# Moving the mixer's q/k/index-q, gMLP and merged-output transposes from TensorE to 16-bit-plane DMA transposes

A Trainium2 kernel in Tile, reviewed for correctness before it was run.

## The reference

~~~python
import jax, jax.numpy as jnp
from jax import lax
import numpy as np
D_MODEL = 1024
BATCH = 1
SEQ = 256
DEPTH = 2
D_FF = 2816
CHUNK = 128
A_GROUPS = 4
A_GROUP_CH = 128
A_HALF = A_GROUPS * A_GROUP_CH
N_HEADS = 8
HEAD_DIM = 64
ATT_W = N_HEADS * HEAD_DIM
IDX_HEADS = 8
IDX_DIM = 64
TOPK_MAX = 256
Q_BLOCK = 128
ROPE_THETA = 10000.0
EPS = 1e-6
SPLIT_SIZES = (A_HALF, A_HALF, ATT_W, ATT_W, ATT_W, IDX_HEADS * IDX_DIM, IDX_DIM, IDX_HEADS, D_MODEL, D_MODEL)
SPLIT_POINTS = tuple(int(v) for v in np.cumsum(SPLIT_SIZES)[:-1])
N_IN = int(sum(SPLIT_SIZES))
kernel_name = "hybrid_gmlp_dsa_macaron"
def _rms_norm(x, g):
    xf = x.astype(jnp.float32)
    y = xf * lax.rsqrt(jnp.mean(xf * xf, axis=-1, keepdims=True) + EPS)
    return (y * g.astype(jnp.float32)).astype(x.dtype)
def _layer_norm(x, g, b):
    xf = x.astype(jnp.float32)
    mu = jnp.mean(xf, axis=-1, keepdims=True)
    var = jnp.mean(jnp.square(xf - mu), axis=-1, keepdims=True)
    y = (xf - mu) * lax.rsqrt(var + EPS)
    return (y * g.astype(jnp.float32) + b.astype(jnp.float32)).astype(x.dtype)
def _swiglu(h, w_gu, w_down):
    gate, up = jnp.split(h @ w_gu, 2, axis=-1)
    return (jax.nn.silu(gate) * up) @ w_down
def _rope(x, pos):
    d = x.shape[-1]
    inv = ROPE_THETA ** (-jnp.arange(0, d, 2, dtype=jnp.float32) / d)
    ang = pos.astype(jnp.float32)[:, None] * inv[None, :]
    cos = jnp.cos(ang)[None, :, None, :].astype(x.dtype)
    sin = jnp.sin(ang)[None, :, None, :].astype(x.dtype)
    x1, x2 = x[..., : d // 2], x[..., d // 2:]
    return jnp.concatenate([x1 * cos - x2 * sin, x2 * cos + x1 * sin], axis=-1)
def _gmlp_spatial(u, v, ln_g, ln_b, w_s, b_s):
    B, T, _ = u.shape
    u = jax.nn.gelu(u)
    v = _layer_norm(jax.nn.gelu(v), ln_g, ln_b)
    vb = v.reshape(B, T // CHUNK, CHUNK, A_GROUPS, A_GROUP_CH)
    mask = jnp.tril(jnp.ones((CHUNK, CHUNK), dtype=bool))
    ws = jnp.where(mask[None], w_s, jnp.zeros((), w_s.dtype))
    mixed = jnp.einsum('gts,bnsgc->bntgc', ws, vb) + b_s.T[:, :, None]
    return u * mixed.reshape(B, T, A_HALF)
def _dsa_attention(q, k, v, q_idx, k_idx, w_idx):
    B, T, H, Dh = q.shape
    L = k.shape[1]
    topk = min(TOPK_MAX, L // 4)
    nb = T // Q_BLOCK
    idx_scale = (IDX_DIM ** -0.5) * (IDX_HEADS ** -0.5)
    att_scale = HEAD_DIM ** -0.5
    kpos = jnp.arange(L, dtype=jnp.int32)
    qpos = jnp.arange(T, dtype=jnp.int32).reshape(nb, Q_BLOCK)
    gather = jax.vmap(lambda a, i: a[i])
    def to_blocks(a):
        return a.reshape((B, nb, Q_BLOCK) + a.shape[2:]).swapaxes(0, 1)
    def one_block(args):
        qb, qib, wb, pb = args
        logits = jnp.einsum('bqhd,bsd->bqhs', qib, k_idx).astype(jnp.float32)
        score = jnp.einsum('bqhs,bqh->bqs', jax.nn.relu(logits), wb.astype(jnp.float32)) * idx_scale
        causal = kpos[None, :] <= pb[:, None]
        score = jnp.where(causal[None], score, -jnp.inf)
        _, sel = lax.top_k(score, topk)
        k_sel = gather(k, sel)
        v_sel = gather(v, sel)
        s = jnp.einsum('bqhd,bqkhd->bhqk', qb, k_sel).astype(jnp.float32) * att_scale
        valid = sel <= pb[None, :, None]
        s = jnp.where(valid[:, None], s, -jnp.inf)
        p = jax.nn.softmax(s, axis=-1).astype(v.dtype)
        return jnp.einsum('bhqk,bqkhd->bqhd', p, v_sel)
    out = lax.map(one_block, (to_blocks(q), to_blocks(q_idx), to_blocks(w_idx), qpos))
    return out.swapaxes(0, 1).reshape(B, T, H * Dh)
def _hybrid_mixer(h, w_in, b_gate, gmlp_ln_g, gmlp_ln_b, gmlp_w_s, gmlp_b_s, w_pa, w_pb, w_out):
    B, T, _ = h.shape
    proj = h @ w_in
    u, va, q, k, v, qi, ki, wi, g_a, g_b = jnp.split(proj, SPLIT_POINTS, axis=-1)
    pos = jnp.arange(T, dtype=jnp.int32)
    y_a = _gmlp_spatial(u, va, gmlp_ln_g, gmlp_ln_b, gmlp_w_s, gmlp_b_s) @ w_pa
    q = _rope(q.reshape(B, T, N_HEADS, HEAD_DIM), pos)
    k = _rope(k.reshape(B, T, N_HEADS, HEAD_DIM), pos)
    v = v.reshape(B, T, N_HEADS, HEAD_DIM)
    qi = _rope(qi.reshape(B, T, IDX_HEADS, IDX_DIM), pos)
    ki = _rope(ki[:, :, None, :], pos)[:, :, 0, :]
    y_b = _dsa_attention(q, k, v, qi, ki, wi) @ w_pb
    gates = jax.nn.sigmoid(jnp.concatenate([g_a, g_b], axis=-1) + b_gate)
    gate_a, gate_b = jnp.split(gates, 2, axis=-1)
    return (gate_a * y_a + gate_b * y_b) @ w_out
def setup_inputs(seed: int = 0) -> dict:
    key = jax.random.key(seed)
    ks = jax.random.split(key, 20)
    f32 = jnp.float32
    def nrm(k, shape, scale):
        return jax.random.normal(k, shape, f32) * scale
    def gain(k, shape):
        return 1.0 + 0.05 * jax.random.normal(k, shape, f32)
    return {
        "x": jax.random.normal(ks[0], (BATCH, SEQ, D_MODEL), f32),
        "ffn1_norm": gain(ks[1], (DEPTH, D_MODEL)),
        "ffn1_w_gu": nrm(ks[2], (DEPTH, D_MODEL, 2 * D_FF), D_MODEL ** -0.5),
        "ffn1_w_down": nrm(ks[3], (DEPTH, D_FF, D_MODEL), D_FF ** -0.5),
        "mix_norm": gain(ks[4], (DEPTH, D_MODEL)),
        "w_in": nrm(ks[5], (DEPTH, D_MODEL, N_IN), D_MODEL ** -0.5),
        "b_gate": nrm(ks[6], (DEPTH, 2 * D_MODEL), 0.02),
        "gmlp_ln_g": gain(ks[7], (DEPTH, A_HALF)),
        "gmlp_ln_b": nrm(ks[8], (DEPTH, A_HALF), 0.02),
        "gmlp_w_s": nrm(ks[9], (DEPTH, A_GROUPS, CHUNK, CHUNK), 0.5 * CHUNK ** -0.5),
        "gmlp_b_s": 1.0 + 0.1 * jax.random.normal(ks[10], (DEPTH, A_GROUPS, CHUNK), f32),
        "w_pa": nrm(ks[11], (DEPTH, A_HALF, D_MODEL), A_HALF ** -0.5),
        "w_pb": nrm(ks[12], (DEPTH, ATT_W, D_MODEL), ATT_W ** -0.5),
        "w_out": nrm(ks[13], (DEPTH, D_MODEL, D_MODEL), D_MODEL ** -0.5),
        "ffn2_norm": gain(ks[14], (DEPTH, D_MODEL)),
        "ffn2_w_gu": nrm(ks[15], (DEPTH, D_MODEL, 2 * D_FF), D_MODEL ** -0.5),
        "ffn2_w_down": nrm(ks[16], (DEPTH, D_FF, D_MODEL), D_FF ** -0.5),
        "final_norm": gain(ks[17], (D_MODEL,)),
    }
def reference(x, ffn1_norm, ffn1_w_gu, ffn1_w_down, mix_norm, w_in, b_gate, gmlp_ln_g, gmlp_ln_b,
              gmlp_w_s, gmlp_b_s, w_pa, w_pb, w_out, ffn2_norm, ffn2_w_gu, ffn2_w_down, final_norm):
    for l in range(DEPTH):
        x = x + 0.5 * _swiglu(_rms_norm(x, ffn1_norm[l]), ffn1_w_gu[l], ffn1_w_down[l])
        x = x + _hybrid_mixer(_rms_norm(x, mix_norm[l]), w_in[l], b_gate[l], gmlp_ln_g[l], gmlp_ln_b[l],
                              gmlp_w_s[l], gmlp_b_s[l], w_pa[l], w_pb[l], w_out[l])
        x = x + 0.5 * _swiglu(_rms_norm(x, ffn2_norm[l]), ffn2_w_gu[l], ffn2_w_down[l])
    return _rms_norm(x, final_norm)
_drawn_inputs = setup_inputs
def setup_inputs(seed=0):
    import zlib
    import numpy as np
    out = dict(_drawn_inputs(seed))
    spreads = {}
    factors = {'b_gate': 8.0, 'gmlp_ln_g': 5.261, 'gmlp_ln_b': 8.0}
    for name, (base, spread) in spreads.items():
        noise = np.random.default_rng([zlib.crc32(name.encode()), seed]).standard_normal(out[name].shape)
        drawn = base * np.exp(spread * noise) if base else spread * noise
        out[name] = __import__('jax').numpy.asarray(drawn.astype(out[name].dtype))
    for name, factor in factors.items():
        out[name] = (out[name] * factor).astype(out[name].dtype)
    return out
~~~

## The kernel before

This version passed the check below.

~~~python
from contextlib import ExitStack
import numpy as np
import concourse.bass as bass
import concourse.tile as tile
from concourse import mybir
from concourse.masks import make_identity
from concourse._compat import with_exitstack
F32 = mybir.dt.float32
F32R = mybir.dt.float32r
I32 = mybir.dt.int32
U16 = mybir.dt.uint16
AF = mybir.ActivationFunctionType
OP = mybir.AluOpType
AX = mybir.AxisListType
ET = mybir.EngineType
PSUM = bass.MemoryType.PSUM
P = 128
T = 256
D = 1024
DEPTH = 2
DFF = 2816
FC = DFF // 256
NH = 8
HD = 64
TOPK = 64
GW = 424
EPS = 1e-6
SC_FILL = -3.0e38
SC_TAKEN = -3.4e38
NEG = -1.0e30
RSQRT_GUESS = float(0x5F3759DF - 2 ** 31 - 2 ** 22)
IDX_SCALE = float(np.float32(64 ** -0.5) * np.float32(8 ** -0.5))
WARM = 38
XLOAD = 5
RAW_BUFS = 4
SPL_BUFS = 6
CONST_PAD = 416
@with_exitstack
def hybrid_kernel(ctx: ExitStack, tc: tile.TileContext, a: dict, out: bass.AP):
    nc = tc.nc
    V, S, G, PE = nc.vector, nc.scalar, nc.gpsimd, nc.tensor
    const = ctx.enter_context(tc.tile_pool(name="const", bufs=1))
    wraw = ctx.enter_context(tc.tile_pool(name="wraw", bufs=RAW_BUFS))
    wspl = ctx.enter_context(tc.tile_pool(name="wspl", bufs=SPL_BUFS))
    keep = ctx.enter_context(tc.tile_pool(name="keep", bufs=1))
    work = ctx.enter_context(tc.tile_pool(name="work", bufs=2))
    small = ctx.enter_context(tc.tile_pool(name="small", bufs=2))
    psum = ctx.enter_context(tc.tile_pool(name="psum", bufs=2, space=PSUM))
    def bank(tag, bufs):
        return psum.tile([P, 512], F32, name=tag, tag=tag, bufs=bufs)
    X = [keep.tile([P, D], F32, name=f"x{t}") for t in range(2)]
    specs = []
    for l in range(DEPTH):
        def ffn(f):
            def gu(j):
                for q in range(4):
                    specs.append((a[f"gu{f}"][l, j, q], 2, 512))
            def dn(j):
                for kk in range(2):
                    specs.append((a[f"dn{f}"][l, 2 * j + kk], 1, 1024))
            for j in range(FC):
                gu(j)
                if j:
                    dn(j - 1)
            dn(FC - 1)
        ffn(1)
        for kind, c in PROJ:
            for q in range(4):
                if kind == "w":
                    specs.append((a["win"][l, c, q], 2, 512))
                else:
                    specs.append((a["wg"][l, c, q], 2, GW))
        for k in range(4):
            specs.append((a["pa"][l, k], 1, 1024))
        for k in range(4):
            specs.append((a["pb"][l, k], 1, 1024))
        for k in range(8):
            specs.append((a["wo"][l, k], 1, 1024))
        ffn(2)
    load = nc.sync.dma_start
    raws, wts = {}, {}
    state = {"dma": 0, "split": 0, "use": 0}
    def issue_dma():
        n = state["dma"]
        if n >= len(specs):
            return
        src, k, w = specs[n]
        r = wraw.tile([P, 1024], F32, name="raw", tag="raw")
        if n == 0:
            for b in range(k):
                load(r[:, b * w:(b + 1) * w], src[:, b * w:(b + 1) * w])
            load(xt[:, 2:4], a["xt"][:, 2:4])
        else:
            load(r[:, :k * w], src)
        if n == 1:
            load(xt[:, 4:], a["xt"][:, 4:])
        if n == XLOAD:
            for t in range(2):
                load(X[t], a["x"][t])
        raws[n] = r
        state["dma"] = n + 1
    def issue_split(before=None):
        n = state["split"]
        if n >= len(specs):
            return
        while state["dma"] <= n:
            issue_dma()
        _, k, w = specs[n]
        r = raws.pop(n)
        hi = wspl.tile([P, 1024], F32R, name="hi", tag="hi")
        lo = wspl.tile([P, 1024], F32R, name="lo", tag="lo")
        m = k * w
        for b in range(2):
            c = slice(b * m // 2, (b + 1) * m // 2)
            if before is not None:
                before(b)
            S.copy(hi[:, c], r[:, c])
            V.tensor_tensor(lo[:, c], r[:, c], hi[:, c].bitcast(F32), OP.subtract)
        wts[n] = (hi[:, :m].rearrange("p (k w) -> p k w", k=k),
                  lo[:, :m].rearrange("p (k w) -> p k w", k=k))
        state["split"] = n + 1
        issue_dma()
    def take(count):
        n = state["use"]
        state["use"] = n + count
        while state["split"] < n + count:
            issue_split()
        return list(range(n, n + count))
    def done(n):
        wts.pop(n)
        issue_split()
    xt = keep.tile([P, 8, T], F32, name="xt", tag="gg")
    warm = const.tile([P, P], mybir.dt.bfloat16, name="warm")
    V.memset(warm, 0.0)
    table = const.tile([P, 1], F32, name="table")
    gains = const.tile([P, 3 * DEPTH, 8], F32, name="gains")
    nc.scalar.dma_start(gains, a["gains"])
    nc.scalar.dma_start(xt[:, :2], a["xt"][:, :2])
    const.tile([P, CONST_PAD // 4], F32, name="pad")
    ident = const.tile([P, P], F32, name="ident")
    make_identity(nc, ident)
    cs = const.tile([P, 2, 2, HD], F32, name="cs")
    def bcast(dst, src):
        load(dst, bass.AP(tensor=src.tensor, offset=src.offset, ap=[[0, P]] + [list(x) for x in src.ap]))
    def rsqrt(dst, v, scale, eng, plus=None):
        h = small.tile([P, 1], F32, name="rs_h", tag="rs_h")
        if plus is None:
            eng.tensor_scalar(h, v, 0.5 * scale, 0.5 * EPS, op0=OP.mult, op1=OP.add)
        else:
            eng.tensor_scalar(h, v, plus, 0.5 * scale, op0=OP.add, op1=OP.mult)
        sh = small.tile([P, 1], I32, name="rs_s", tag="rs_s")
        V.tensor_scalar(sh, h.bitcast(I32), 1, None, op0=OP.logical_shift_right)
        y = small.tile([P, 1], F32, name="rs_y", tag="rs_y")
        eng.tensor_scalar(y.bitcast(I32), sh, -1.0, RSQRT_GUESS, op0=OP.mult, op1=OP.add)
        u = small.tile([P, 1], F32, name="rs_u", tag="rs_u")
        for i in range(3):
            to = dst if i == 2 else y
            if eng is V:
                V.scalar_tensor_tensor(u, y, h, y, op0=OP.mult, op1=OP.mult)
                V.scalar_tensor_tensor(to, u, 1.5, y, op0=OP.subtract, op1=OP.mult)
            else:
                eng.tensor_scalar(u, y, y, h, op0=OP.mult, op1=OP.mult)
                eng.tensor_scalar(to, u, 1.5, y, op0=OP.subtract, op1=OP.mult)
    rstd = [None, None]
    xhi, xlo = [None, None], [None, None]
    def stats(t, eng=None):
        junk = work.tile([P, D], mybir.dt.bfloat16, name="junk", tag="junk", bufs=1)
        ss = small.tile([P, 1], F32, name="ss", tag="ss")
        S.activation(junk, X[t], AF.Square, accum_out=ss)
        rstd[t] = small.tile([P, 1], F32, name="rstd", tag="rstd", bufs=4)
        rsqrt(rstd[t], ss, 1.0 / D, eng or G)
    def new_xT(t):
        xhi[t] = keep.tile([P, 8, P], F32R, name=f"xhi{t}", tag=f"xhi{t}")
        xlo[t] = keep.tile([P, 8, P], F32R, name=f"xlo{t}", tag=f"xlo{t}")
    def xT_trans(t, h, src, tr=None):
        tr = tr or bank("tr", 2)
        for i in range(4):
            PE.transpose(tr[:, i * P:(i + 1) * P], src[:, h * 512 + i * P:h * 512 + (i + 1) * P], ident)
        return tr
    def xT_split(t, k, tr, gain, parts=(0, 1)):
        g = gains[:, gain, k:k + 1]
        split_gain(t, k, tr[:, (k % 4) * P:(k % 4 + 1) * P], g, parts)
    def split_gain(t, k, v, g, parts=(0, 1)):
        if 0 in parts:
            S.activation(xhi[t][:, k, :], v, AF.Copy, scale=g)
        if 1 in parts:
            V.scalar_tensor_tensor(xlo[t][:, k, :], v, g, xhi[t][:, k, :].bitcast(F32),
                                   op0=OP.mult, op1=OP.subtract)
    def xT_half(t, h, src, gain):
        tr = xT_trans(t, h, src)
        if gain is None:
            v = tr.rearrange("p (k q) -> p k q", k=4)
            S.copy(xhi[t][:, 4 * h:4 * h + 4, :], v)
            V.tensor_tensor(xlo[t][:, 4 * h:4 * h + 4, :], v,
                            xhi[t][:, 4 * h:4 * h + 4, :].bitcast(F32), OP.subtract)
            return
        for part in range(2):
            for k in range(4 * h, 4 * h + 4):
                xT_split(t, k, tr, gain, (part,))
    def mm3(dst, shi, slo, whi, wlo, start, stop, between=None):
        for n, (a1, b1) in enumerate(((shi, whi), (shi, wlo), (slo, whi))):
            PE.matmul(dst, a1, b1, start=start and n == 0, stop=stop and n == 2)
            if between is not None:
                between()
    hooks, steps = [], []
    def step():
        while steps:
            try:
                next(steps[0])
                return
            except StopIteration:
                steps.pop(0)
    def run_hooks():
        todo = hooks[:]
        hooks.clear()
        for f in todo:
            f()
    def proj(tiles, t, w, last, mid=True):
        ps = bank("acc", 2)
        for q, n in enumerate(tiles):
            whi, wlo = wts[n]
            for kk in range(2):
                k = 2 * q + kk
                mm3(ps[:, :w], xhi[t][:, k, :], xlo[t][:, k, :], whi[:, kk, :], wlo[:, kk, :],
                    k == 0, k == 7, step)
            if last:
                done(n)
            if q == 2 and mid:
                run_hooks()
        return ps
    def ffn_sub(l, f, gain_next, first=None, ahead=None, final=None):
        acc = [[None, None], [None, None]]
        hT = {}
        def h_evac(j, t, ps):
            sg = work.tile([P, 256], F32, name="sg", tag="sg")
            S.activation(sg, ps[:, :256], AF.Silu, scale=rstd[t])
            h = work.tile([P, 256], F32, name="h", tag="h", bufs=3)
            V.scalar_tensor_tensor(h, ps[:, 256:], rstd[t], sg, op0=OP.mult, op1=OP.mult)
            return h
        def h_split(j, t, v):
            hh = wspl.tile([P, 2, P], F32R, name="hh", tag="hh", bufs=4)
            hl = wspl.tile([P, 2, P], F32R, name="hl", tag="hl", bufs=4)
            S.copy(hh, v)
            V.tensor_tensor(hl, v, hh.bitcast(F32), OP.subtract)
            hT[j, t] = (hh, hl)
        def h_trans(j, t, h):
            tr = bank("tr", 2)
            for i in range(2):
                PE.transpose(tr[:, i * P:(i + 1) * P], h[:, i * P:(i + 1) * P], ident)
            h_split(j, t, tr[:, :256].rearrange("p (k q) -> p k q", k=2))
        def h_send(h):
            pl = work.tile([P, 2, 256], U16, name="planes", tag="sc")
            S.copy(pl, h.bitcast(U16).rearrange("p (c b) -> p b c", b=2))
            plT = work.tile([P, 4, P], U16, name="planesT", tag="wk")
            nc.sync.dma_start_transpose(plT, pl.rearrange("p b c -> p (b c)"))
            return plT
        def h_join(j, t, plT):
            w = work.tile([P, 2, P], F32, name="words", tag="rp2")
            V.tensor_copy(w.bitcast(U16).rearrange("p k (q b) -> p b k q", b=2),
                          plT.rearrange("p (b k) q -> p b k q", b=2))
            h_split(j, t, w)
        def down(j, t, tiles, last):
            hh, hl = hT[j, t]
            for n2 in range(2):
                if j == 0:
                    acc[t][n2] = bank("dn", 4)
                for kk in range(2):
                    whi, wlo = wts[tiles[kk]]
                    c = slice(n2 * 512, (n2 + 1) * 512)
                    mm3(acc[t][n2], hh[:, kk, :], hl[:, kk, :], whi[:, 0, c], wlo[:, 0, c],
                        j == 0 and kk == 0, final is not None and (j, t, n2, kk) == (FC - 3, 1, 1, 1))
            if last:
                for kk in range(2):
                    done(tiles[kk])
        for j in range(FC):
            if j == 0 and first is not None:
                p0, p1 = first()
                h0 = h_evac(j, 0, p0)
                h1 = h_evac(j, 1, p1)
            else:
                if j == FC - 3 and ahead is not None:
                    ahead()
                tiles = take(4)
                h0 = h_evac(j, 0, proj(tiles, 0, 512, False))
                if j < FC - 1:
                    s0 = h_send(h0)
                h1 = h_evac(j, 1, proj(tiles, 1, 512, True))
            if j == 0:
                if first is not None:
                    s0 = h_send(h0)
                s1 = h_send(h1)
                hooks.append(lambda s0=s0: h_join(0, 0, s0))
                hooks.append(lambda s1=s1: h_join(0, 1, s1))
                continue
            if j < FC - 1:
                s1 = h_send(h1)
                dt = take(2)
                down(j - 1, 0, dt, False)
                down(j - 1, 1, dt, True)
                h_join(j, 0, s0)
                hooks.append(lambda j=j, s1=s1: h_join(j, 1, s1))
            else:
                h_trans(j, 0, h0)
        dt = take(4)
        js = (FC - 2, FC - 1)
        if final is not None:
            final(acc, hT, dt, lambda: h_trans(FC - 1, 1, h1))
            return
        def tail(t, n2, pre=None):
            for idx, j in enumerate(js):
                hh, hl = hT[j, t]
                for kk in range(2):
                    n = dt[2 * idx + kk]
                    whi, wlo = wts[n]
                    c = slice(n2 * 512, (n2 + 1) * 512)
                    mm3(acc[t][n2], hh[:, kk, :], hl[:, kk, :], whi[:, 0, c], wlo[:, 0, c],
                        False, idx == 1 and kk == 1)
                    if t == 1 and n2 == 1:
                        done(n)
                if pre is not None and idx == 0:
                    pre()
        tail(0, 0, pre=lambda: h_trans(FC - 1, 1, h1))
        residual(0, 0, acc[0][0], 0.5)
        tail(0, 1)
        residual(0, 1, acc[0][1], 0.5)
        new_xT(0)
        tail(1, 0, pre=lambda: xT_half(0, 0, X[0], gain_next))
        residual(1, 0, acc[1][0], 0.5)
        xT_half(0, 1, X[0], gain_next)
        stats(0)
        tail(1, 1)
        residual(1, 1, acc[1][1], 0.5)
        stats(1)
        hooks.append(lambda: next_t1(gain_next))
    def next_t1(gain):
        new_xT(1)
        xT_half(1, 0, X[1], gain)
        xT_half(1, 1, X[1], gain)
    def residual(t, n2, ps, scale):
        c = slice(n2 * 512, (n2 + 1) * 512)
        V.scalar_tensor_tensor(X[t][:, c], ps, scale, X[t][:, c], op0=OP.mult, op1=OP.add)
    def mixer_loads(l):
        bs = small.tile([P, 4], F32, name="bs", tag="bs", bufs=1)
        load(bs, a["bs"][l])
        ws = work.tile([P, 4, P], F32, name="ws", tag="ws", bufs=1)
        load(ws, a["ws"][l])
        G.affine_select(ws, ws, pattern=[[0, 4], [1, P]], compare_op=OP.is_ge, fill=0.0, base=0,
                        channel_multiplier=-1)
        lng = work.tile([P, 512], F32, name="lng", tag="lng", bufs=1)
        bcast(lng, a["lng"][l])
        lnb = work.tile([P, 512], F32, name="lnb", tag="lnb", bufs=1)
        bcast(lnb, a["lnb"][l])
        def load_bias(c):
            b = small.tile([P, GW], F32, name="bias", tag="bias")
            bcast(b, a["bg"][l, c])
            return b
        return bs, ws, lng, lnb, load_bias, {0: load_bias(0)}
    def mixer(l, loads):
        bs, ws, lng, lnb, load_bias, biases = loads
        qT = keep.tile([P, 4, T], F32, name="qT", tag="qT")
        kT = keep.tile([P, 4, T], F32, name="kT", tag="kT")
        qiT = keep.tile([P, 4, T], F32, name="qiT", tag="qiT")
        kiT = keep.tile([P, T], F32, name="kiT")
        vv = keep.tile([P, 2, 512], F32, name="vv")
        uu = keep.tile([P, 2, 512], F32, name="uu")
        gg = keep.tile([P, 2, 2048], F32, name="gg", tag="gg")
        wi = small.tile([P, 2, 8], F32, name="wi", bufs=1)
        vn = [None, None]
        def rope(dst, src, t, heads, copies=1):
            w = heads * HD
            C = cs[:, t, 0, :]
            Sn = cs[:, t, 1, :]
            v = src.rearrange("p (h d) -> p h d", d=HD)
            t1 = work.tile([P, 512], F32, name="rp1", tag="rp1", bufs=1)
            t2 = work.tile([P, 512], F32, name="rp2", tag="rp2", bufs=2)
            a1 = t1[:, :w].rearrange("p (h d) -> p h d", d=HD)
            a2 = t2[:, :w].rearrange("p (h d) -> p h d", d=HD)
            V.scalar_tensor_tensor(a1, v, rstd[t], C[:, None, :].to_broadcast([P, heads, HD]),
                                   op0=OP.mult, op1=OP.mult)
            for h in range(2):
                o = slice(32 * h, 32 * h + 32)
                i = slice(32 - 32 * h, 64 - 32 * h)
                V.scalar_tensor_tensor(a2[:, :, o], v[:, :, i], rstd[t],
                                       Sn[:, None, o].to_broadcast([P, heads, 32]),
                                       op0=OP.mult, op1=OP.mult)
            if copies == 1:
                V.tensor_tensor(dst, t1[:, :w], t2[:, :w], OP.add)
            else:
                V.tensor_tensor(dst, t1[:, None, :w].to_broadcast([P, copies, w]),
                                t2[:, None, :w].to_broadcast([P, copies, w]), OP.add)
        def headsT(dst, src, t):
            tr = bank("tr", 2)
            for i in range(4):
                PE.transpose(tr[:, i * P:(i + 1) * P], src[:, i * P:(i + 1) * P], ident)
            S.copy(dst[:, :, t * P:(t + 1) * P], tr.rearrange("p (k q) -> p k q", k=4))
        def kiTrans(src, t):
            tr = bank("tr", 2)
            PE.transpose(tr[:, :P], src, ident)
            S.copy(kiT[:, t * P:(t + 1) * P], tr[:, :P])
        def gates(c, t, ps, bias):
            lo = max(0, GW * c - 72)
            hi = GW * c + 352
            o = lo - (GW * c - 72)
            V.scalar_tensor_tensor(gg[:, t, lo:hi], ps[:, o:GW], rstd[t], bias[:, o:GW],
                                   op0=OP.mult, op1=OP.add)
        sel = [None, None]
        def index_scores(t):
            n = (t + 1) * P
            banks = [bank("dn", 4) for _ in range(4 if t else 2)]
            rr = []
            for g in range(len(banks) // 2):
                per = 4 if t == 0 else 2
                for i in range(per):
                    for par in range(2):
                        pair = g * per + i
                        PE.matmul(banks[2 * g + par][:, i * n:(i + 1) * n],
                                  qiT[64 * par:64 * par + 64, pair, t * P:(t + 1) * P],
                                  kiT[64 * par:64 * par + 64, :n], start=True, stop=True)
            for b, bk in enumerate(banks):
                r = work.tile([P, 512], F32, name="rr", tag="b2", bufs=4)
                S.activation(r, bk, AF.Relu)
                rr.append(r)
            sc = work.tile([P, T], F32, name="sc", tag="sc")
            first = True
            for h in range(NH):
                pair, par = divmod(h, 2)
                per = 4 if t == 0 else 2
                g, i = divmod(pair, per)
                src = rr[2 * g + par][:, i * n:(i + 1) * n]
                if first:
                    V.tensor_scalar(sc[:, :n], src, wi[:, t, h:h + 1], None, op0=OP.mult)
                else:
                    V.scalar_tensor_tensor(sc[:, :n], src, wi[:, t, h:h + 1], sc[:, :n],
                                           op0=OP.mult, op1=OP.add)
                first = False
            V.tensor_scalar(sc[:, :n], sc[:, :n], IDX_SCALE, None, op0=OP.mult)
            wk = work.tile([P, T], F32, name="wk", tag="wk")
            G.affine_select(wk[:, :n], sc[:, :n], pattern=[[-1, n]], compare_op=OP.is_ge, fill=SC_FILL,
                            base=t * P, channel_multiplier=1)
            for r in range(TOPK // 8):
                m8 = small.tile([P, 8], F32, name="m8", tag="m8")
                V.max(m8, wk[:, :n])
                V.match_replace(wk[:, :n], m8, wk[:, :n], SC_TAKEN)
            V.tensor_scalar(wk[:, :n], wk[:, :n], -3.2e38, NEG, op0=OP.is_gt, op1=OP.mult)
            sel[t] = keep.tile([P, T], F32, name=f"sel{t}")
            G.affine_select(sel[t][:, :n], wk[:, :n], pattern=[[-1, n]], compare_op=OP.is_ge, fill=NEG,
                            base=t * P, channel_multiplier=1)
        probs = [None, None]
        rden = [None, None]
        def attn_scores(t):
            n = (t + 1) * P
            per = 4 if t == 0 else 2
            banks = [bank("dn", 4) for _ in range(8 // per)]
            for g in range(len(banks) // 2):
                for i in range(per):
                    for par in range(2):
                        pair = g * per + i
                        PE.matmul(banks[2 * g + par][:, i * n:(i + 1) * n],
                                  qT[64 * par:64 * par + 64, pair, t * P:(t + 1) * P],
                                  kT[64 * par:64 * par + 64, pair, :n], start=True, stop=True)
            pr = keep.tile([P, NH, n], F32, name=f"pr{t}")
            mx = small.tile([P, NH], F32, name="mx", tag="mx")
            den = small.tile([P, NH], F32, name="den", tag="den")
            nb = len(banks)
            for b, bk in enumerate(banks):
                g, par = divmod(b, 2)
                s = work.tile([P, per, n], F32, name="satt", tag="b2", bufs=4)
                V.scalar_tensor_tensor(s, bk.rearrange("p (h n) -> p h n", h=per), HD ** -0.5,
                                       sel[t][:, None, :n].to_broadcast([P, per, n]),
                                       op0=OP.mult, op1=OP.add)
                V.tensor_reduce(mx[:, b * per:(b + 1) * per], s, AX.X, OP.max, negate=True)
                for i in range(per):
                    e = b * per + i
                    h = 2 * (g * per + i) + par
                    S.activation(pr[:, h, :], s[:, i, :], AF.Exp, bias=mx[:, e:e + 1],
                                 accum_out=den[:, h:h + 1])
            rden[t] = small.tile([P, NH], F32, name=f"rden{t}", bufs=1)
            V.reciprocal(rden[t], den)
            probs[t] = pr
        def attn_out(t):
            pr = probs[t]
            pv = bank("dn", 4)
            jobs = [(h + i, s) for h in range(0, NH, 2) for s in range(t + 1) for i in range(2)]
            pTs = {}
            for b in range(-4, len(jobs), 4):
                if b + 4 < len(jobs):
                    tr = bank("tr", 2)
                    group = jobs[b + 4:b + 8]
                    hs = slice(group[0][0], group[-1][0] + 1)
                    V.tensor_tensor(pr[:, hs, :], pr[:, hs, :],
                                    rden[t][:, hs, None].to_broadcast([P, hs.stop - hs.start, (t + 1) * P]),
                                    OP.mult)
                    for _ in range(3):
                        yield
                    for i, (h, s) in enumerate(group):
                        PE.transpose(tr[:, i * P:(i + 1) * P], pr[:, h, s * P:(s + 1) * P], ident)
                    pTs[b + 4] = work.tile([P, 4, P], F32, name="pT", tag="b2", bufs=4)
                    S.copy(pTs[b + 4], tr.rearrange("p (k q) -> p k q", k=4))
                    for _ in range(4):
                        yield
                if b < 0:
                    continue
                pT = pTs.pop(b)
                for i, (h, s) in enumerate(jobs[b:b + 4]):
                    r = slice(h % 2 * HD, h % 2 * HD + HD)
                    PE.matmul(pv[r, h // 2 * P:(h // 2 + 1) * P], vv[:, s, h * HD:(h + 1) * HD], pT[:, i, :],
                              start=(s == 0), stop=(s == t))
                for _ in range(3):
                    yield
            new_operand("oo", t)
            split("oo", t, pv)
        opT = {}
        def new_operand(key, t):
            if t == 0:
                tags = ("qT", "kT") if key == "gm" else ("ooh", "ool")
                opT[key] = [keep.tile([P, 2, 4, P], F32R, name=f"{key}{x}", tag=tags[x])
                            for x in range(2)]
            opT[key, t] = tuple(o[:, t] for o in opT[key])
        def split(key, t, ps):
            dhi, dlo = opT[key, t]
            v = ps.rearrange("p (k q) -> p k q", k=4)
            S.copy(dhi, v)
            V.tensor_tensor(dlo, v, dhi.bitcast(F32), OP.subtract)
        def operandT(key, src, t):
            new_operand(key, t)
            tr = bank("tr", 2)
            for i in range(4):
                PE.transpose(tr[:, i * P:(i + 1) * P], src[:, i * P:(i + 1) * P], ident)
            split(key, t, tr)
        def layer_norm(t, ge):
            st = small.tile([P, 6], F32, name="bst", tag="bst")
            V.bn_stats(st, ge)
            mv = small.tile([P, 2], F32, name="bmv", tag="bmv")
            V.bn_aggr(mv, st)
            r = small.tile([P, 1], F32, name="lnr", tag="lnr")
            rsqrt(r, mv[:, 1:2], 1.0, V)
            V.scalar_tensor_tensor(ge, ge, mv[:, 0:1], lng, op0=OP.subtract, op1=OP.mult)
            if t == 0:
                both = keep.tile([P, 2, 512], F32, name="vn", tag="qiT")
                vn[0], vn[1] = both[:, 0, :], both[:, 1, :]
            V.scalar_tensor_tensor(vn[t], ge, r, lnb, op0=OP.mult, op1=OP.add)
        gm = [None, None]
        def spatial(t):
            ps = bank("dn", 4)
            for g in range(4):
                PE.matmul(ps[:, g * P:(g + 1) * P], ws[:, g, :], vn[t][:, g * P:(g + 1) * P],
                          start=True, stop=True)
            gm[t] = uu[:, t, :]
            for g in range(4):
                c = slice(g * P, (g + 1) * P)
                V.scalar_tensor_tensor(gm[t][:, c], ps[:, c], bs[:, g:g + 1], uu[:, t, c],
                                       op0=OP.add, op1=OP.mult)
        roped = {}
        def evac(kind, c, t, ps, bias):
            if kind == "g":
                if c == 0:
                    ki = work.tile([P, 2, HD], F32, name="ki", tag="ki")
                    rope(ki, ps[:, :HD], t, 1, copies=2)
                    V.tensor_scalar(wi[:, t, :], ps[:, HD:HD + 8], rstd[t], None, op0=OP.mult)
                    roped["ki", t] = ki
                    hooks.append(lambda: kiTrans(ki.rearrange("p c d -> p (c d)"), t))
                gates(c, t, ps, bias)
                return
            if c in (2, 3, 5):
                dst = {2: qT, 3: kT, 5: qiT}[c]
                r = work.tile([P, 512], F32, name="roped", tag="roped", bufs=3)
                rope(r, ps, t, NH)
                hooks.append(lambda: headsT(dst, r, t))
            elif c == 4:
                S.activation(vv[:, t, :], ps, AF.Copy, scale=rstd[t])
            elif c == 0:
                S.activation(uu[:, t, :], ps, AF.Gelu_apprx_tanh, scale=rstd[t])
                hooks.append(lambda: spatial(t))
            elif c == 1:
                ge = work.tile([P, 512], F32, name="ge", tag="ge")
                S.activation(ge, ps, AF.Gelu_apprx_tanh, scale=rstd[t])
                layer_norm(t, ge)
        after = {
            3: [lambda: index_scores(0)],
            4: [lambda: index_scores(1)],
            6: [lambda: attn_scores(0)],
            8: [lambda: attn_scores(1)],
            9: [lambda: operandT("gm", gm[0], 0)],
            10: [lambda: operandT("gm", gm[1], 1)],
        }
        for i, (kind, c) in enumerate(PROJ):
            hooks.extend(after.get(i, []))
            if i >= 9:
                steps.append(attn_out(i - 9))
            tiles = take(4)
            bias = None
            w = 512
            if kind == "g":
                w = GW
                bias = biases.pop(c)
                if c + 1 < 5:
                    biases[c + 1] = load_bias(c + 1)
            evac(kind, c, 0, proj(tiles, 0, w, False), bias)
            evac(kind, c, 1, proj(tiles, 1, w, True), bias)
        while steps:
            step()
        for t in range(2):
            S.activation(gg[:, t, :], gg[:, t, :], AF.Sigmoid)
        def outproj(key, t, n2, tiles, last, ps=None):
            ps = ps or bank("dn", 4)
            dhi, dlo = opT[key, t]
            c = slice(n2 * 512, (n2 + 1) * 512)
            for k in range(4):
                whi, wlo = wts[tiles[k]]
                mm3(ps, dhi[:, k, :], dlo[:, k, :], whi[:, 0, c], wlo[:, 0, c], k == 0, k == 3)
                if last:
                    done(tiles[k])
            return ps
        tiles = take(4)
        for t in range(2):
            for n2 in range(2):
                ps = outproj("gm", t, n2, tiles, t == 1 and n2 == 1)
                c = slice(n2 * 512, (n2 + 1) * 512)
                V.tensor_tensor(gg[:, t, c], ps, gg[:, t, c], OP.mult)
        tiles = take(4)
        def merge(t, n2, last):
            ps = outproj("oo", t, n2, tiles, last)
            c = slice(n2 * 512, (n2 + 1) * 512)
            d = slice(1024 + n2 * 512, 1024 + (n2 + 1) * 512)
            V.tensor_tensor(gg[:, t, d], ps, gg[:, t, d], OP.mult)
            V.tensor_tensor(gg[:, t, c], gg[:, t, c], gg[:, t, d], OP.add)
        merge(0, 0, False)
        merge(0, 1, False)
        new_xT(0)
        merge(1, 0, False)
        xT_half(0, 0, gg[:, 0, :], None)
        xT_half(0, 1, gg[:, 0, :], None)
        merge(1, 1, True)
        acc = [[bank("dn", 4) for _ in range(2)] for _ in range(2)]
        def wout(t, n2, ks, tiles, rel, mid=None):
            c = slice(n2 * 512, (n2 + 1) * 512)
            for k, n in zip(ks, tiles):
                whi, wlo = wts[n]
                mm3(acc[t][n2], xhi[t][:, k, :], xlo[t][:, k, :], whi[:, 0, c], wlo[:, 0, c],
                    k == 0, k == 7)
                if rel:
                    done(n)
                if mid is not None and k == ks[1]:
                    mid()
        ta = take(4)
        wout(0, 0, range(4), ta, False)
        def m1():
            new_xT(1)
            xT_half(1, 0, gg[:, 1, :], None)
            xT_half(1, 1, gg[:, 1, :], None)
        wout(0, 1, range(4), ta, False, mid=m1)
        wout(1, 0, range(4), ta, False)
        wout(1, 1, range(4), ta, True)
        tb = take(4)
        wout(0, 0, range(4, 8), tb, False)
        residual(0, 0, acc[0][0], 1.0)
        wout(0, 1, range(4, 8), tb, False)
        residual(0, 1, acc[0][1], 1.0)
        gain = 3 * l + 2
        x0 = xhi[0], xlo[0]
        new_xT(0)
        wout(1, 0, range(4, 8), tb, False, mid=lambda: xT_half(0, 0, X[0], gain))
        residual(1, 0, acc[1][0], 1.0)
        xT_half(0, 1, X[0], gain)
        stats(0)
        wout(1, 1, range(4, 8), tb, True)
        residual(1, 1, acc[1][1], 1.0)
        stats(1)
        hooks.append(lambda: next_t1(gain))
    def first():
        with tc.manual_schedule(engines={ET.PE, ET.Activation, ET.DVE}):
            S.activation(table, warm[:, :1], AF.Silu)
            wm = bank("dn", 4)
            for _ in range(WARM):
                PE.matmul(wm[:, :P], warm, warm, start=True, stop=True)
            ps = [bank("dn", 4) for _ in range(2)]
            new_xT(0)
            new_xT(1)
            for q in range(4):
                issue_dma()
                def before(b):
                    k = 2 * q + b
                    for t in range(2):
                        split_gain(t, k, xt[:, k, t * P:(t + 1) * P], gains[:, 0, k:k + 1])
                issue_split(before)
                whi, wlo = wts[q]
                for kk in range(2):
                    k = 2 * q + kk
                    for n, (x, w) in enumerate(((xhi, whi), (xlo, whi), (xhi, wlo))):
                        for t in range(2):
                            PE.matmul(ps[t], x[t][:, k, :], w[:, kk, :], start=k == 0 and n == 0,
                                      stop=k == 7 and n == 2)
        state["use"] = 4
        for q in range(4):
            done(q)
        for t in range(2):
            stats(t, V)
        load(cs, a["rope"])
        return ps
    fin = {}
    def final_load():
        fin["g"] = keep.tile([P, D], F32, name="fgain", tag="qT")
        bcast(fin["g"], a["fgain"])
    def final(acc, hT, tiles, h_last):
        o = keep.tile([P, 2, D], F32, name="o", tag="gg")
        s3 = small.tile([P, 4], F32, name="s3", tag="s3", bufs=1)
        def products(ps, t, c, start, mid=None):
            n = 0
            for idx, j in enumerate((FC - 2, FC - 1)):
                hh, hl = hT[j, t]
                for kk in range(2):
                    whi, wlo = wts[tiles[2 * idx + kk]]
                    mm3(ps, hh[:, kk, :], hl[:, kk, :], whi[:, 0, c], wlo[:, 0, c],
                        start and n == 0, n == 3)
                    n += 1
                if idx == 0 and mid is not None:
                    mid()
        def add(t, c, ps):
            V.scalar_tensor_tensor(X[t][:, c], ps, 0.5, X[t][:, c], op0=OP.mult, op1=OP.add)
        def square(c, i):
            S.activation(junk[:, c], X[1][:, c], AF.Square, accum_out=s3[:, i:i + 1])
        lo, hi, a3, a4 = slice(0, 512), slice(512, 1024), slice(512, 768), slice(768, 1024)
        products(acc[0][0], 0, lo, False, h_last)
        add(0, lo, acc[0][0])
        add(1, hi, acc[1][1])
        products(acc[0][1], 0, hi, False)
        add(0, hi, acc[0][1])
        stats(0, V)
        for c in (lo, hi):
            G.tensor_tensor(o[:, 0, c], X[0][:, c], fin["g"][:, c], OP.mult)
        products(acc[1][0], 1, lo, False)
        add(1, lo, acc[1][0])
        junk = work.tile([P, D], mybir.dt.bfloat16, name="junk", tag="junk", bufs=1)
        square(lo, 0)
        G.tensor_tensor(o[:, 1, lo], X[1][:, lo], fin["g"][:, lo], OP.mult)
        for i, c in ((1, a3), (2, a4)):
            ps = bank("acc", 2)
            products(ps[:, :256], 1, c, True)
            add(1, c, ps[:, :256])
            square(c, i)
            if i == 1:
                V.tensor_scalar(s3[:, 3:4], s3[:, 0:1], s3[:, 1:2], D * EPS, op0=OP.add, op1=OP.add)
                S.activation(o[:, 0, lo], o[:, 0, lo], AF.Copy, scale=rstd[0])
                load(out[0, :P, lo], o[:, 0, lo])
        S.activation(o[:, 0, hi], o[:, 0, hi], AF.Copy, scale=rstd[0])
        load(out[0, :P, hi], o[:, 0, hi])
        V.tensor_tensor(o[:, 1, hi], X[1][:, hi], fin["g"][:, hi], OP.mult)
        r1 = small.tile([P, 1], F32, name="rstd", tag="rstd", bufs=4)
        rsqrt(r1, s3[:, 2:3], 1.0 / D, V, s3[:, 3:4])
        S.activation(o[:, 1, lo], o[:, 1, lo], AF.Copy, scale=r1)
        nc.scalar.dma_start(out[0, P:, lo], o[:, 1, lo])
        V.tensor_scalar(o[:, 1, hi], o[:, 1, hi], r1, None, op0=OP.mult)
        load(out[0, P:, hi], o[:, 1, hi])
    for l in range(DEPTH):
        loads = []
        ffn_sub(l, 1, 3 * l + 1, None if l else first, lambda: loads.extend(mixer_loads(l)))
        mixer(l, loads)
        if l + 1 < DEPTH:
            ffn_sub(l, 2, 3 * (l + 1))
        else:
            ffn_sub(l, 2, None, ahead=final_load, final=final)
PROJ = [("g", 0), ("w", 5), ("w", 3), ("w", 2), ("w", 4), ("w", 1), ("w", 0),
        ("g", 1), ("g", 2), ("g", 3), ("g", 4)]
def _rope_tables():
    inv = (np.float32(10000.0) ** (-np.arange(0, HD, 2, dtype=np.float32) / np.float32(HD))).astype(np.float32)
    ang = np.arange(T, dtype=np.float32)[:, None] * inv[None, :]
    c, s = np.cos(ang).astype(np.float32), np.sin(ang).astype(np.float32)
    both = np.stack([np.concatenate([c, c], 1), np.concatenate([-s, s], 1)], 1)
    return np.ascontiguousarray(both.reshape(2, P, 2, HD).transpose(1, 0, 2, 3))
def _layout(i):
    L = DEPTH
    ca = np.ascontiguousarray
    r = {"x": ca(i["x"].reshape(2, P, D)),
         "xt": ca(i["x"].reshape(T, 8, P).transpose(2, 1, 0))}
    for f in (1, 2):
        g = i[f"ffn{f}_w_gu"].reshape(L, 4, 2, P, 2, FC, 256)
        r[f"gu{f}"] = ca(g.transpose(0, 5, 1, 3, 2, 4, 6)).reshape(L, FC, 4, P, 1024)
        r[f"dn{f}"] = ca(i[f"ffn{f}_w_down"].reshape(L, 22, P, 1024))
    w = i["w_in"]
    a = w[:, :, :3072].reshape(L, 4, 2, P, 6, 512)
    r["win"] = ca(a.transpose(0, 4, 1, 3, 2, 5)).reshape(L, 6, 4, P, 1024)
    a = w[:, :, 3072:].reshape(L, 4, 2, P, 5, GW)
    r["wg"] = ca(a.transpose(0, 4, 1, 3, 2, 5)).reshape(L, 5, 4, P, 2 * GW)
    bg = np.concatenate([np.zeros((L, 72), np.float32), i["b_gate"]], 1)
    r["bg"] = ca(bg.reshape(L, 5, GW))
    r["pa"] = ca(i["w_pa"].reshape(L, 4, P, 1024))
    r["pb"] = ca(i["w_pb"].reshape(L, 4, P, 1024))
    r["wo"] = ca(i["w_out"].reshape(L, 8, P, 1024))
    g = np.stack([i["ffn1_norm"], i["mix_norm"], i["ffn2_norm"]], 1).reshape(3 * L, 8, P)
    r["gains"] = ca(g.transpose(2, 0, 1))
    r["lng"] = ca(i["gmlp_ln_g"])
    r["lnb"] = ca(i["gmlp_ln_b"])
    r["ws"] = ca(i["gmlp_w_s"].transpose(0, 3, 1, 2))
    r["bs"] = ca(i["gmlp_b_s"].transpose(0, 2, 1))
    r["fgain"] = ca(i["final_norm"])
    r["rope"] = _rope_tables()
    return r
def kernel(**inputs):
    import concourse.bacc as _bacc
    from concourse.bass_utils import run_bass_kernel_spmd as _run
    nc = _bacc.Bacc("TRN2", target_bir_lowering=False, num_devices=1)
    arrays, args = {}, {}
    for name, v in _layout({k: np.asarray(v) for k, v in inputs.items()}).items():
        arrays[f"in_{name}_dram"] = v
        args[name] = nc.dram_tensor(f"in_{name}_dram", v.shape, mybir.dt.from_np(v.dtype),
                                    kind="ExternalInput").ap()
    out = nc.dram_tensor("out_0_dram", (1, T, D), F32, kind="ExternalOutput").ap()
    with tile.TileContext(nc) as tc:
        with tc.manual_schedule(engines={ET.SP}):
            hybrid_kernel(tc, args, out)
    r = _run(nc, [arrays], core_ids=[0])
    return r.results[0]["out_0_dram"]
~~~

## The change

The change generalises the FFN's existing trick (split an fp32 tile into two uint16 planes, transpose the planes by DMA, interleave the halves again) into three helpers, `planes`, `turn` and `join`. It then uses them for the roped q, k and index-q heads, for the gMLP output and for half of the second merged tile. This frees TensorE from those fp32 transposes and eases pressure on the `tr` PSUM banks. Each transfer is sent one or more projection steps before its data is needed, so its latency hides behind matmuls.

~~~diff
--- before.py
+++ after.py
@@ -160,8 +160,20 @@
                 V.scalar_tensor_tensor(to, u, 1.5, y, op0=OP.subtract, op1=OP.mult)
             else:
                 eng.tensor_scalar(u, y, y, h, op0=OP.mult, op1=OP.mult)
                 eng.tensor_scalar(to, u, 1.5, y, op0=OP.subtract, op1=OP.mult)
+    def planes(src, tag):
+        pl = work.tile([P, 2, src.shape[-1]], U16, name="planes", tag=tag)
+        S.copy(pl, src.bitcast(U16).rearrange("p (c b) -> p b c", b=2))
+        return pl
+    def turn(pl, tag, bufs=None):
+        k = pl.shape[-1] // P
+        plT = work.tile([P, 2, k, P], U16, name="planesT", tag=tag, bufs=bufs)
+        nc.sync.dma_start_transpose(plT.rearrange("p b k q -> p (b k) q"), pl.rearrange("p b c -> p (b c)"))
+        return plT
+    def join(dst, plT, eng):
+        (S.copy if eng is S else eng.tensor_copy)(
+            dst.bitcast(U16).rearrange("p k (q b) -> p b k q", b=2), plT)
     rstd = [None, None]
     xhi, xlo = [None, None], [None, None]
     def stats(t, eng=None):
         junk = work.tile([P, D], mybir.dt.bfloat16, name="junk", tag="junk", bufs=1)
@@ -185,10 +197,10 @@
             S.activation(xhi[t][:, k, :], v, AF.Copy, scale=g)
         if 1 in parts:
             V.scalar_tensor_tensor(xlo[t][:, k, :], v, g, xhi[t][:, k, :].bitcast(F32),
                                    op0=OP.mult, op1=OP.subtract)
-    def xT_half(t, h, src, gain):
-        tr = xT_trans(t, h, src)
+    def xT_half(t, h, src, gain, turned=False):
+        tr = src if turned else xT_trans(t, h, src)
         if gain is None:
             v = tr.rearrange("p (k q) -> p k q", k=4)
             S.copy(xhi[t][:, 4 * h:4 * h + 4, :], v)
             V.tensor_tensor(xlo[t][:, 4 * h:4 * h + 4, :], v,
@@ -247,18 +259,11 @@
             tr = bank("tr", 2)
             for i in range(2):
                 PE.transpose(tr[:, i * P:(i + 1) * P], h[:, i * P:(i + 1) * P], ident)
             h_split(j, t, tr[:, :256].rearrange("p (k q) -> p k q", k=2))
-        def h_send(h):
-            pl = work.tile([P, 2, 256], U16, name="planes", tag="sc")
-            S.copy(pl, h.bitcast(U16).rearrange("p (c b) -> p b c", b=2))
-            plT = work.tile([P, 4, P], U16, name="planesT", tag="wk")
-            nc.sync.dma_start_transpose(plT, pl.rearrange("p b c -> p (b c)"))
-            return plT
         def h_join(j, t, plT):
             w = work.tile([P, 2, P], F32, name="words", tag="rp2")
-            V.tensor_copy(w.bitcast(U16).rearrange("p k (q b) -> p b k q", b=2),
-                          plT.rearrange("p (b k) q -> p b k q", b=2))
+            join(w, plT, V)
             h_split(j, t, w)
         def down(j, t, tiles, last):
             hh, hl = hT[j, t]
             for n2 in range(2):
@@ -282,19 +287,19 @@
                     ahead()
                 tiles = take(4)
                 h0 = h_evac(j, 0, proj(tiles, 0, 512, False))
                 if j < FC - 1:
-                    s0 = h_send(h0)
+                    s0 = turn(planes(h0, "sc"), "wk")
                 h1 = h_evac(j, 1, proj(tiles, 1, 512, True))
             if j == 0:
                 if first is not None:
-                    s0 = h_send(h0)
-                s1 = h_send(h1)
+                    s0 = turn(planes(h0, "sc"), "wk")
+                s1 = turn(planes(h1, "sc"), "wk")
                 hooks.append(lambda s0=s0: h_join(0, 0, s0))
                 hooks.append(lambda s1=s1: h_join(0, 1, s1))
                 continue
             if j < FC - 1:
-                s1 = h_send(h1)
+                s1 = turn(planes(h1, "sc"), "wk")
                 dt = take(2)
                 down(j - 1, 0, dt, False)
                 down(j - 1, 1, dt, True)
                 h_join(j, 0, s0)
@@ -387,13 +392,11 @@
                 V.tensor_tensor(dst, t1[:, :w], t2[:, :w], OP.add)
             else:
                 V.tensor_tensor(dst, t1[:, None, :w].to_broadcast([P, copies, w]),
                                 t2[:, None, :w].to_broadcast([P, copies, w]), OP.add)
-        def headsT(dst, src, t):
-            tr = bank("tr", 2)
-            for i in range(4):
-                PE.transpose(tr[:, i * P:(i + 1) * P], src[:, i * P:(i + 1) * P], ident)
-            S.copy(dst[:, :, t * P:(t + 1) * P], tr.rearrange("p (k q) -> p k q", k=4))
+        def headsT(dst, pl, t):
+            plT = turn(pl, "plT")
+            hooks.append(lambda: join(dst[:, :, t * P:(t + 1) * P], plT, S))
         def kiTrans(src, t):
             tr = bank("tr", 2)
             PE.transpose(tr[:, :P], src, ident)
             S.copy(kiT[:, t * P:(t + 1) * P], tr[:, :P])
@@ -520,14 +523,15 @@
             dhi, dlo = opT[key, t]
             v = ps.rearrange("p (k q) -> p k q", k=4)
             S.copy(dhi, v)
             V.tensor_tensor(dlo, v, dhi.bitcast(F32), OP.subtract)
-        def operandT(key, src, t):
-            new_operand(key, t)
-            tr = bank("tr", 2)
-            for i in range(4):
-                PE.transpose(tr[:, i * P:(i + 1) * P], src[:, i * P:(i + 1) * P], ident)
-            split(key, t, tr)
+        def gm_send(t):
+            gmT[t] = turn(planes(gm[t], "ge"), "plT")
+        def gm_join(t):
+            new_operand("gm", t)
+            w = work.tile([P, 4, P], F32, name="words", tag="rp2")
+            join(w, gmT[t], S)
+            split("gm", t, w.rearrange("p k q -> p (k q)"))
         def layer_norm(t, ge):
             st = small.tile([P, 6], F32, name="bst", tag="bst")
             V.bn_stats(st, ge)
             mv = small.tile([P, 2], F32, name="bmv", tag="bmv")
@@ -538,9 +542,9 @@
             if t == 0:
                 both = keep.tile([P, 2, 512], F32, name="vn", tag="qiT")
                 vn[0], vn[1] = both[:, 0, :], both[:, 1, :]
             V.scalar_tensor_tensor(vn[t], ge, r, lnb, op0=OP.mult, op1=OP.add)
-        gm = [None, None]
+        gm, gmT = [None, None], [None, None]
         def spatial(t):
             ps = bank("dn", 4)
             for g in range(4):
                 PE.matmul(ps[:, g * P:(g + 1) * P], ws[:, g, :], vn[t][:, g * P:(g + 1) * P],
@@ -564,9 +568,10 @@
             if c in (2, 3, 5):
                 dst = {2: qT, 3: kT, 5: qiT}[c]
                 r = work.tile([P, 512], F32, name="roped", tag="roped", bufs=3)
                 rope(r, ps, t, NH)
-                hooks.append(lambda: headsT(dst, r, t))
+                pl = planes(r, "ge")
+                hooks.append(lambda: headsT(dst, pl, t))
             elif c == 4:
                 S.activation(vv[:, t, :], ps, AF.Copy, scale=rstd[t])
             elif c == 0:
                 S.activation(uu[:, t, :], ps, AF.Gelu_apprx_tanh, scale=rstd[t])
@@ -578,11 +583,11 @@
         after = {
             3: [lambda: index_scores(0)],
             4: [lambda: index_scores(1)],
             6: [lambda: attn_scores(0)],
-            8: [lambda: attn_scores(1)],
-            9: [lambda: operandT("gm", gm[0], 0)],
-            10: [lambda: operandT("gm", gm[1], 1)],
+            8: [lambda: attn_scores(1), lambda: gm_send(0)],
+            9: [lambda: gm_join(0), lambda: gm_send(1)],
+            10: [lambda: gm_join(1)],
         }
         for i, (kind, c) in enumerate(PROJ):
             hooks.extend(after.get(i, []))
             if i >= 9:
@@ -630,8 +635,9 @@
         merge(1, 0, False)
         xT_half(0, 0, gg[:, 0, :], None)
         xT_half(0, 1, gg[:, 0, :], None)
         merge(1, 1, True)
+        g1T = turn(planes(gg[:, 1, 512:1024], "ge"), "b2", 4)
         acc = [[bank("dn", 4) for _ in range(2)] for _ in range(2)]
         def wout(t, n2, ks, tiles, rel, mid=None):
             c = slice(n2 * 512, (n2 + 1) * 512)
             for k, n in zip(ks, tiles):
@@ -646,11 +652,14 @@
         wout(0, 0, range(4), ta, False)
         def m1():
             new_xT(1)
             xT_half(1, 0, gg[:, 1, :], None)
-            xT_half(1, 1, gg[:, 1, :], None)
+        def m2():
+            w = work.tile([P, 4, P], F32, name="words", tag="b2", bufs=4)
+            join(w, g1T, S)
+            xT_half(1, 1, w.rearrange("p k q -> p (k q)"), None, True)
         wout(0, 1, range(4), ta, False, mid=m1)
-        wout(1, 0, range(4), ta, False)
+        wout(1, 0, range(4), ta, False, mid=m2)
         wout(1, 1, range(4), ta, True)
         tb = take(4)
         wout(0, 0, range(4, 8), tb, False)
         residual(0, 0, acc[0][0], 1.0)
~~~

## The check

The check is the build for the chip, then a run in the instruction-level simulator with its race detector on. The run must end, and the outputs must be finite and agree with the reference within bounds. The ways it can end:

A. it passes
B. a data race: two accesses to the same memory (SBUF, PSUM or DRAM) that nothing orders, a PSUM bank conflict among them
C. a semaphore race: a wait that different increments can meet, or an increment or clear that is not ordered with a wait and can change what the wait sees
D. deadlock or hang: instructions wait on each other for ever, whether the build finds the cycle, the simulator stops, or the run times out
E. NaN or inf turns up in an output or on the way
F. wrong values: finite, but they differ from the reference by more than the check allows
G. a read of memory that was never written or still holds another tile's data, or an access out of bounds
H. the build refuses the kernel: no space, an operand or instruction that the hardware rules do not allow, or a check of the builder such as low-precision accumulation
I. the chip stops the program with an error

## The review, before the run

**SBUF space.** This is the tightest place. `turn(pl, "plT")` adds a tag of 2 × 2048 B in `work`; the other new tiles fit existing slots.
- With 32 B padding, the bytes per partition before are: const 2432, wraw 16384, wspl 57344, keep 84992, work 43008, small 4416. The sum is 208576.
- After the change it is 212672. The Trainium skill's SBUF page gives 224 − 16 = 208 KiB, which is 212992.
- That leaves 320 B for anything the framework reserves. It fits by count, but this place deserves the least trust.

**Slots against hook order.** `run_hooks` copies and clears the list first, so the `join` that `headsT` appends runs one `proj` later.
- `ge` (2 slots): planes of step i, t=0 are written in `evac` and read by `turn` inside the next `proj`. The third plane tile is written after the first was sent, and so on through all six. The last is sent at i=4, t=0, before `ge` is first written at i=5. `gm_send(0)` comes at i=8 and `gm_send(1)` at i=9.
- `plT` (2 slots): each hook list holds the previous `join` before the next `headsT`, so at most one older tile is live. `gm_join(0)` precedes `gm_send(1)`.
- `b2` (4 slots): `g1T` and its `words` come after `while steps: step()`, when every `pT` has been read. `bufs=4` matches the other users of the tag.
- `rp2`: `words` is written and consumed within `gm_join`.

**SP order.** The SP queue is in program order, so a blocked transpose holds up later weight loads. Each transpose waits only on work whose weights were loaded earlier in the code. `g1T` depends on `merge(1, 1, True)`, whose tiles were taken beforehand. No cycle is found.

**Data ready before use.**
- qiT joins at i=2, t=0 and t=1; `index_scores(0)` runs at i=3 and `index_scores(1)` at i=4.
- kT joins at i=2, t=1 and i=3, t=0. qT joins at i=3, t=1 and i=4, t=0's successor `proj`, t=1. `attn_scores(0)` runs at i=6.
- `vn` takes the `qiT` slot at i=5, after both score passes. `new_operand("gm", 0)` takes `qT`/`kT` at i=9, after `attn_scores(1)` at i=8.
- `spatial(0)` and `spatial(1)` run at i=6, t=1 and i=7, t=0, before their sends.
- `m2` fills xhi/xlo[1] columns 4 to 7 midway through `wout(1, 0, range(4), ...)`, which reads only 0 to 3. Columns 4 to 7 are read under `tb`.

**Layout.** `turn` gives plT[p, b, k, q] = pl[q, b, k·128+p]. `join` writes half b of word q in block k, so dst[p, k, q] = src[q, k·128+p], as the old TensorE transpose did. For `h`, k = 2 reproduces the old `(b k)` order. `gg[:, 1, 512:1024]` is exactly the half that `xT_half(1, 1, gg[:, 1, :], None)` used, taken after the final add.

**Numerics.** ScalarE computes in fp32, and every uint16 value survives the round trip. The old `h_send` already made such copies on ScalarE. Both halves of every word are written, so no byte stays uninitialised.

**Operand rules.** `S.copy` now writes a pattern with three free dims (b, k, q). VectorE did the same shape in the old `h_join`, but ScalarE is new here. `dst[:, :, t * P:(t + 1) * P]` is bitcast from 4-byte to 2-byte elements on a slice; only whole tiles were resized that way before. The innermost step is 1, so scaling is well defined. The transpose grows from 512 to 1024 uint16 columns on 128 partitions, still 2-byte, SBUF to SBUF and from SP.

**Ordering and PSUM.** All crossbar transposes come from `nc.sync`, one stream. Tile tracks every access. PSUM bank counts stay 2 + 2 + 4, with fewer `tr` uses.

**Closures.** `dst`, `pl`, `t` and `plT` are locals of one call each. `eng is S` compares the same saved object.

Chances: A 79%, B 3%, C 1%, D 3%, E 1%, F 3%, G 2%, H 7%, I 1%.

Forecast: A

## The result

The version passed the check. It also gave the right result on a Trainium2 chip.

## Which parts matter

Each of these was run through the same check:

- the change without its part at lines 251 to 286 (from `def h_send(h):`) of the kernel before: was refused by the build ("ValueError: Input dims and shape must have the same length. input_dims = [["p"], ["b", "k"], ["q"]], input_shape = [128, 2, 2, 128] /   line 241, in proj: run_hooks() /   line 229, in run_hooks: f()")

## Why

**The plane format is a contract, and both ends keep it.** `turn` now returns a 4-D tile `[P, 2, k, P]`, and the DMA fills it through `plT.rearrange("p b k q -> p (b k) q")`. Output block b·k + i is therefore plane b, column block i. `join` writes `dst.bitcast(U16).rearrange("p k (q b) -> p b k q", b=2)`, so half b of word q in block i comes from the same plane and block. Each word lands where the TensorE transpose that was replaced put it.

The run with a part left out shows how tight this contract is. Without lines 251 to 286, the old `h_join` stays while other call sites already use `turn`. The old `"p (b k) q -> p b k q"` then meets `[128, 2, 2, 128]`, and the build refuses it. That slip cannot pass silently. Another block order at one end alone would have mixed up blocks and halves (not run).

**The added hook step still lands before each reader.** `run_hooks` copies and clears the list, so the `join` appended by `headsT` runs one `proj` after the `turn`. Counted over `PROJ`:

| operand | join, t=0 | join, t=1 | first reader |
|---|---|---|---|
| qiT | i=2, t=0 | i=2, t=1 | `index_scores(0)` at i=3 |
| kT | i=3, t=0 | i=3, t=1 | `attn_scores(0)` at i=6 |
| qT | i=4, t=0 | i=4, t=1 | `attn_scores(0)` at i=6 |

`index_scores(1)`, at i=4, also comes before `vn` takes the `qiT` slot at i=5. A score hook placed ahead of its join would have read an unwritten operand (not run).

**The gMLP path.** `spatial(0)` runs at i=6 and `spatial(1)` at i=7. The sends are at i=8 and i=9, the joins at i=9 and i=10. `new_operand("gm", 0)` takes the `qT` and `kT` slots at i=9, after `attn_scores(1)` at i=8 has read them.

**The merged half.** `g1T` is made after `merge(1, 1, True)`, which ends with the add into `gg[:, t, c]`. `m2` fills blocks 4 to 7 of `xhi[1]` and `xlo[1]` inside `wout(1, 0, range(4), ta, ...)`, which reads only blocks 0 to 3. Blocks 4 to 7 are first read for t=1 under `tb`, later in the code. Hanging `m2` on a later call that reads those blocks would have put the read first (not run).

**The SP queue.** Weight loads and transposes share `nc.sync`. In code order, the loads and the arithmetic behind each plane tile, and the reads that free the slot the transpose fills, come before that transpose, so it depends on no load queued behind it. The run ended, which agrees.

**Numerics.** A uint16 value fits fp32 exactly, and the skill's ScalarE page gives that engine's compute as FP32. A copy through ScalarE therefore keeps the halves, and every half-word is written.

**Not settled.** The runs do not show how much SBUF remained, only that the build accepted the allocation. No run isolates a hook position, a slot count or `m2`.

## On a chip

The Trainium skill's DMA page says that two crossbar-transpose streams in flight together can silently corrupt both outputs. In the code every DMA transpose is issued from `nc.sync`, which is one stream. The version also gave the right result on a Trainium2 chip, though nothing shown says how many runs that covers.

## The review in hindsight

The forecast of A was right. Three steps decided it: following `run_hooks` with its copy-and-clear, deriving dst[p, k, q] = src[q, k·128+p] through `turn` and `join`, and seeing that `wout(1, 0, range(4), ...)` does not read what `m2` writes.

There is one real flaw. The review wrote "kT joins at i=2, t=1 and i=3, t=0" and put the first qT join at "i=3, t=1". Those are the hook runs in which `headsT` issues the `turn`. The joins come one `proj` later: kT at i=3, t=0 and t=1, and qT at i=4, t=0 and t=1. The extra `hooks.append` inside `headsT`, which the review had itself described, shows this. The slip was harmless because `attn_scores(0)` runs at i=6, after the real joins; with a reader between the stated join and the real one, the same miscount would have cleared a real fault.

Its doubts about SBUF space, the ScalarE access pattern and the bitcast of a slice were fair. The build's acceptance closed them.

## What to carry to other kernels

When a helper's result changes shape, list every producer and consumer: here the run that kept the old `h_join` beside the new `turn` was refused by the build. When one step is split into a send and a later join through a self-clearing hook list, count the join's own trip as well as the send's, and set each against the first reader of what it writes and the next owner of the slot it reads. When transposes move to DMA, check whether more than one stream transposes and, if so, that the streams are serialised; two in flight together can silently corrupt both outputs.
